# A change to a kernel

A Trainium2 kernel in raw Bass. Each change is traced through the code before it is run; then its result is given, and at the end why.

## The inputs

From the reference program:

~~~python
D_MODEL = 1024
BATCH = 1
SEQ = 128
DEPTH = 2
DEC_BATCH = 1
DEC_SEQ = 512
PAST_LEN = 128
GRID_W = 64
ATTN_WIDTH = 512
N_HEADS = 8
N_KV_HEADS = 2
HEAD_DIM = 64
GQA = N_HEADS // N_KV_HEADS
ROPE_THETA = 10000.0
ROT_PAIRS = HEAD_DIM // 4
Q_BLOCK = 128
SSM_WIDTH = 512
SSM_HEADS = 8
SSM_HEAD_DIM = 64
SSM_GROUPS = 2
SSM_STATE = 64
CONV_W = 5
CHUNK = 128
N_EXPERTS = 16
EC_FACTOR = 2
EXPERT_FF = 1024
EPS = 1e-6
MIX_WIDTH = ATTN_WIDTH + SSM_WIDTH
Q_DIM = N_HEADS * HEAD_DIM
KV_DIM = N_KV_HEADS * HEAD_DIM
BC_DIM = SSM_GROUPS * SSM_STATE
CONV_DIM = SSM_WIDTH + 2 * BC_DIM
IN_DIM = Q_DIM + 2 * KV_DIM + CONV_DIM + SSM_WIDTH + 2 * SSM_HEADS
SPLITS = (Q_DIM, Q_DIM + KV_DIM, Q_DIM + 2 * KV_DIM, Q_DIM + 2 * KV_DIM + CONV_DIM,
          Q_DIM + 2 * KV_DIM + CONV_DIM + SSM_WIDTH)
kernel_name = "hybrid_attn_ssd_ec_diffusion_step"
~~~

The reference program's inputs, by name, type and shape:

~~~text
x_prompt: float32 [1, 128, 1024]
x_sample: float32 [1, 512, 1024]
cache_k: float32 [1, 2, 128, 2, 64]
cache_v: float32 [1, 2, 128, 2, 64]
state_ssm: float32 [1, 2, 2, 8, 64, 64]
c: float32 [1, 1024]
c_ctx: float32 [1024]
norm1: float32 [2, 1024]
norm2: float32 [2, 1024]
ada_w: float32 [2, 1024, 6144]
ada_b: float32 [2, 6144]
w_in: float32 [2, 1024, 2064]
conv_w: float32 [2, 5, 768]
conv_b: float32 [2, 768]
q_norm: float32 [2, 64]
k_norm: float32 [2, 64]
A_log: float32 [2, 2, 8]
dt_bias: float32 [2, 2, 8]
d_skip: float32 [2, 8]
ssm_norm: float32 [2, 512]
w_out: float32 [2, 1024, 1024]
w_router: float32 [2, 1024, 16]
w_gate: float32 [2, 16, 1024, 1024]
w_up: float32 [2, 16, 1024, 1024]
w_down: float32 [2, 16, 1024, 1024]
~~~

## The kernel

This version passes the check below. Parts that the changes do not touch are left out, as marked.

~~~python
from contextlib import ExitStack
import numpy as np
import concourse.bass as bass
from concourse import mybir
F32 = mybir.dt.float32
F32R = mybir.dt.float32r
I32 = mybir.dt.int32
U32 = mybir.dt.uint32
ALU = mybir.AluOpType
ACT = mybir.ActivationFunctionType
AX = mybir.AxisListType
P = 128
D = 1024
KD = D // P
LAYERS = 2
CTX, LAT = 128, 512
TOK = CTX + LAT
NT = TOK // P
HD = 64
HEADS, KVH = 8, 2
GQ = HEADS // KVH
UN = 1 + GQ * LAT // P
XBC = 768
NC_ = XBC // P
# ... lines 25 to 31 left out
GRP = 32
CROW = 32
PAD = 3 * GRP
MAIN = 768
REST = 256
# ... lines 37 to 39 left out
R_ADAB, R_N1, R_N2, R_SN, R_CB, R_CW, R_C, VROWS = 0, 48, 56, 64, 68, 74, 104, 120
B_QN, B_KN, B_AL, B_DTB, B_SK, BCOLS = 0, 64, 128, 144, 160, 168
SETS = ((0, 0, CTX), (1, CTX, LAT))
CW = 132
CL = CW + LAT
XL = CL + 4
def conv_cols(t):
    a = 0 if t == 0 else CW + (t - 1) * P
    return slice(a, a + P)
def build(nc, x_prompt, x_sample, cache_k, cache_v, state, vrows, bparams, rope, ada_first, ada_rest, w_in, w_out,
          w_router, w_exp, x_res, new_k, new_v, new_h):
    ctx = ExitStack()
    with ctx:
        def sb(name, shape, dt=F32):
            return ctx.enter_context(nc.sbuf_tensor(name, shape, dt))
        xn_dram = nc.dram_tensor("normed_rows", (TOK, D), F32, kind="Internal").ap()
        arena = sb("arena", [P, KD * IN_DIM + KD * D])
        RA = sb("RA", [P, NT * D])
# ... lines 58 to 63 left out
        vp = sb("vp", [P, VROWS])
        bp = sb("bp", [P, BCOLS])
        mod = sb("mod", [P, 48, 2])
        amp1 = sb("amp1", [P, KD, 2])
# ... lines 68 to 102 left out
        RC = tb("RC", [P, NT * D])
        RD = tb("RD", [P, NT * 256])
        RE = tb("RE", [P, NC_ * XL])
        RF = tb("RF", [P, NC_ * CL])
# ... lines 107 to 109 left out
        ada1 = sb("ada1", [P, KD, 2 * D])
        PS = ctx.enter_context(nc.psum_tensor("PS", [P, 8 * 512], F32))
        def bank(b, n=512):
            return PS[:, b * 512:b * 512 + n]
        x_t = RA[:, :].rearrange("p (t d) -> p t d", t=NT)
        cat = x_t
# ... lines 116 to 120 left out
        xin = RE[:, :].rearrange("p (c s) -> p c s", c=NC_)
# ... lines 122 to 125 left out
        g1b = RE[:, 0:2 * D].rearrange("p (s d) -> p s d", s=2)
        junk = RE[:, 2 * D:3 * D]
        optmp = RF[:, 0:D]
        mrows = RF[:, 2520:3032]
# ... lines 130 to 150 left out
        xg = RA[0:SLOT, 0:D]
        ys = RA[0:SLOT, D:2 * D]
        hid = RA[:, 2 * D:2 * D + MAIN]
        g2r = RA[0:SLOT, 3 * D:4 * D]
        g2x = RA[96:P, 3 * D:3 * D + 2 * REST].rearrange("p (s c) -> p s c", s=2)
        wa = RE[0:CROW + EXP, 0:LAT]
        wb = RE[0:CROW + EXP, LAT:2 * LAT]
        topv = RE[0:CROW + EXP, 2 * LAT:2 * LAT + CAP_L]
# ... lines 159 to 167 left out
            def at(self, l, n):
                return l * (self.per * self.unit) + (n * self.unit + self.one)
        class Chain:
# ... lines 171 to 175 left out
            def link(self, ins):
                self.n += 1
                ins.then_inc(self.sem, 1)
                self.eng.wait_ge(self.sem, self.rnd * self.per + self.n)
# ... lines 180 to 199 left out
        ada_used = Signal("ada_used", 1)
        ada2_used = Signal("ada2_used", KD)
        rows0 = Signal("rows0", 1)
        rows_act = Signal("rows_act", 1)
        rows_dve = Signal("rows_dve", 1)
        mod_ps = Signal("mod_ps", 1)
# ... lines 206 to 210 left out
        mod_rdy = Signal("mod_rdy", 1)
        ss_rdy = Signal("ss_rdy", 15)
        u_rdy = Signal("u_rdy", 15)
        rstd_rdy = Signal("rstd_rdy", 15)
        xn_rdy = Signal("xn_rdy", 15)
# ... lines 216 to 220 left out
        pads = Signal("pads", 1)
# ... lines 222 to 326 left out
        def _(sp):
# ... lines 328 to 350 left out
            for l in range(LAYERS):
# ... lines 352 to 380 left out
                if l == 0:
                    sp.dma_start(x_res[0:CTX, :], x_prompt).then_inc(x_copied, 16)
                    sp.dma_start(x_res[CTX:TOK, :], x_sample).then_inc(x_copied, 16)
# ... lines 384 to 388 left out
                                 w_exp[bass.ds(E, 1), j * P:(j + 1) * P, :].rearrange("a p n -> (a p) n")
                                 ).then_inc(ew_in[j].sem, 16)
                def gate_up_parts(E):
                    for j in range(4):
                        sp.wait_ge(gu_used.sem, 4 * E + (j - 3))
                        expert_part(E, j)
                def down_parts(E):
                    for j in range(2):
                        sp.wait_ge(dn_used.sem, 2 * E + j)
                        expert_part(E, 4 + j)
                for j in range(6):
                    if j == 0:
                        sp.wait_ge(ip_ps.sem, ip_ps.at(l, 27))
                    elif j == 1:
                        sp.wait_ge(o_ps.sem, o_ps.at(l, GQ + 1))
                    elif j == 4:
                        sp.wait_ge(op_ps.sem, op_ps.at(l, NT))
                    expert_part(l * EXP, j)
                gate_up_parts(l * EXP + 1)
                with sp.Fori(1, EXP - 1) as e:
                    gate_up_parts(l * EXP + e + 1)
                    down_parts(l * EXP + e)
                if l + 1 < LAYERS:
                    sp.wait_ge(stored.sem, stored.at(l, 2 * NT))
                    sp.wait_ge(col_rdy.sem, col_rdy.at(l, 1))
                    vectors(l + 1)
                    first_modulation(l + 1)
                    caches(l + 1)
                down_parts(l * EXP + EXP - 1)
            sp.wait_ge(x_copied, 32)
            sp.wait_ge(stored.sem, stored.at(LAYERS, 0))
            sp.wait_ge(kv_out.sem, kv_out.at(LAYERS, 0))
            sp.wait_ge(h_out.sem, h_out.at(LAYERS, 0))
            sp.wait_ge(landed.sem, landed.at(LAYERS, 0))
        @block.tensor
        def _(pe):
            mm = nc.tensor.matmul
            def transpose_groups(l):
                for g in range(10):
                    if g >= 8:
                        s = (tg_dve, tg_act)[g % 2]
# ... lines 430 to 437 stand in the diff
                pe.wait_ge(tg_dve.sem, tg_dve.at(l, (TG_DVE[1:] + (13,))[use]))
                pe.wait_ge(tg_act.sem, tg_act.at(l, (TG_ACT[1:] + (12,))[use]))
            def tokens_in(l, e):
                n = l * (EXP + 1) + e
                pe.wait_ge(gathered.sem, n * 16 + 16)
                for k in range(8):
                    o = (6 + k // 4) * 512 + (k % 4) * SLOT
                    last = nc.tensor.transpose(PS[:, o:o + SLOT], xg[:, k * P:(k + 1) * P], ident[0:SLOT, 0:SLOT])
                last.then_inc(xT_ps.sem, 1)
            def gate_up(l, e, E):
                pe.wait_ge(xe_rdy.sem, l * (EXP + 1) + (e + 1))
                for k in range(KD):
                    if k % 2 == 0:
                        pe.wait_ge(ew_in[k // 2].sem, E * 16 + 16)
                    w = gate_up_weights(k)
                    for c in range(3):
                        for q in range(4):
                            grp, col_ = (q, c) if q < 3 else (c, 3)
                            last = mm(PS[GRP * q:GRP * (q + 1), c * 512:(c + 1) * 512], xe[:, k, GRP * grp:GRP * (grp + 1)],
                                      w[:, col_, :], start=(k == 0), stop=(k == KD - 1), skip_group_check=True)
                    if k % 2:
                        last.then_inc(gu_used.sem, 1)
            def hidden(E):
                pe.wait_ge(hm_rdy.sem, 3 * E + 3)
                for j in range(6):
                    o = 2560 + j * P if j < 4 else (6 + j - 4) * 512 + 384
                    last = nc.tensor.transpose(PS[:, o:o + P], hid[:, j * P:(j + 1) * P], ident[:, :])
                last.then_inc(ht_ps.sem, 1)
            def down(E):
                pe.wait_ge(ys_rdy.sem, E + 1)
                pe.wait_ge(hd_rdy.sem, E + 1)
                for k in range(KD):
                    if k % 4 == 0:
                        pe.wait_ge(ew_in[4 + k // 4].sem, E * 16 + 16)
                    w = down_weights(k)
                    flags = dict(stop=(k == KD - 1), skip_group_check=True)
                    first = k == 0
                    tok = lambda grp: hdT[:, k, GRP * grp:GRP * (grp + 1)]
                    for q in range(3):
                        mm(PS[GRP * q:GRP * (q + 1), 1536:2048], tok(q), w[:, 0:512], start=first, **flags)
                    for grp in range(2):
                        mm(PS[96:P, 1536 + grp * REST:1536 + (grp + 1) * REST], tok(grp), w[:, MAIN:D],
# ... lines 480 to 482 left out
                    last = mm(PS[96:P, 2048:2304], tok(2), w[:, MAIN:D], start=first, **flags)
# ... lines 484 to 487 left out
            for l in range(LAYERS):
                pe.wait_ge(vec_in.sem, vec_in.at(l, 2))
                nc.tensor.transpose(bank(0, VROWS), vr[0:VROWS, :], ident[0:VROWS, 0:VROWS]).then_inc(vec_ps.sem, 1)
# ... lines 491 to 499 left out
                last.then_inc(ada_used.sem, 1)
                pe.wait_ge(rows_act.sem, rows_act.at(l, 1))
                pe.wait_ge(rows_dve.sem, rows_dve.at(l, 1))
                for i in range(4):
                    last = nc.tensor.transpose(PS[:, 2048 + i * P:2048 + (i + 1) * P], mrows[:, i * P:(i + 1) * P], ident[:, :])
                last.then_inc(mod_ps.sem, 1)
                pe.wait_ge(mod_rdy.sem, mod_rdy.at(l, 1))
# ... lines 507 to 689 left out
                def qk(u):
# ... lines 691 to 698 left out
                    else:
                        for o, n_, k0 in ((0, LAT, 2 * P), (LAT, P, P)):
# ... lines 701 to 705 left out
                def turn(u, g):
# ... lines 707 to 713 left out
                    if g and u:
                        for h in range(KVH):
                            last = nc.tensor.transpose(PS[:, 3072 + h * P:3072 + (h + 1) * P], probs[:, u % 2, h, LAT:LAT + P], ident[:, :])
# ... lines 717 to 760 left out
                for s in range(2):
                    for j in range(KD):
                        o = (s * KD + j) * P
                        last = nc.tensor.transpose(PS[:, o:o + P], mod[:, 16 + j, s:s + 1].to_broadcast([P, P]), ident[:, :])
                last.then_inc(g1_ps.sem, 1)
                values(GQ - 1, (0, 1, 2, 3, 4))
                for g in range(5):
# ... lines 768 to 771 left out
                    b = bank((4, 5, 6, 0, 1)[g])
                    for i in range(4):
                        t, j = (1 + i, 4 + g) if g < 4 else (0, 4 + i)
                        if g == 0 or (g == 4 and i == 0):
                            pe.wait_ge(xn_rdy.sem, xn_rdy.at(l, NT + t + 1))
# ... lines 777 to 782 left out
                def normed_tile(t):
                    pe.wait_ge(xn_rdy.sem, xn_rdy.at(l, 2 * NT + t + 1))
# ... lines 785 to 787 left out
                    for j in range(KD):
                        o = (4 + 2 * (t % 2)) * 512 + j * P
                        last = nc.tensor.transpose(PS[:, o:o + P], x_t[:, t, j * P:(j + 1) * P], ident[:, :])
                    last.then_inc(tg_ps.sem, 1)
                for t in range(NT):
                    if t >= 2:
                        pe.wait_ge(op_ev.sem, op_ev.at(l, t - 1))
                    for hlf in range(2):
                        for k in range(KD):
                            o = (t % 2) * 1024 + hlf * 512
                            w = KD * IN_DIM + k * D + hlf * 512
# ... lines 799 to 807 left out
                for k in range(0, KD, 4):
                    for o, n_, s0 in ((0, LAT, CTX), (LAT, CTX, 0)):
# ... lines 810 to 814 left out
                for t in range(NT):
                    a = (t - 1) * P if t else LAT
                    last = nc.tensor.transpose(PS[:, 1024 + t * P:1024 + (t + 1) * P], lgT[:, a:a + P], ident[:, :])
                last.then_inc(lgt_ps.sem, 1)
                for s in range(2):
                    for j in range(KD):
                        o = 2048 + (s * KD + j) * P
                        last = nc.tensor.transpose(PS[:, o:o + P], mod[:, 40 + j, s:s + 1].to_broadcast([P, P]), ident[:, :])
# ... lines 823 to 849 left out
        def _(act):
# ... lines 851 to 855 left out
            def move_groups(l, amp, shift):
                for g in range(1, 10, 2):
                    act.wait_ge(tg_ps.sem, tg_ps.at(l, g + 1))
                    b = bank(g % 8)
                    if g >= 2:
                        last = put(hT[:, g - 2, CTX:TOK], b, amp(g - 2, 1), shift(g - 2, 1))
                    else:
                        for i in range(4):
                            last = put(hT[:, 4 + i, 0:CTX], b[:, i * P:(i + 1) * P], amp(4 + i, 0), shift(4 + i, 0))
                    last.then_inc(tg_act.sem, 1)
            def put(out, in_, a, s):
                if a is None:
                    return A(out, in_, ACT.Copy)
                if s is None:
                    return A(out, in_, ACT.Copy, scale=a)
                return A(out, in_, ACT.Identity, scale=a, bias=s)
            def shifted(l, t):
                act.wait_ge(tg_ps.sem, tg_ps.at(l, TG_PS[2] + t + 1))
                for j in range(4, KD):
                    o = (4 + 2 * (t % 2)) * 512 + j * P
                    last = put(hT[:, j, t * P:(t + 1) * P], PS[:, o:o + P], amp2[:, j, min(t, 1):min(t, 1) + 1],
                               mod[:, 24 + j, min(t, 1):min(t, 1) + 1])
                last.then_inc(tg_act.sem, 1)
            def silu_gate(E):
                act.wait_ge(gu_used.sem, 4 * E + 4)
                A(hid[0:PAD, 0:512], PS[0:PAD, 0:512], ACT.Silu).then_inc(sg_rdy.sem, 1)
                A(hid[0:PAD, 512:MAIN], PS[0:PAD, 1024:1024 + REST], ACT.Silu).then_inc(sg_rdy.sem, 1)
                A(hid[PAD:P, :].rearrange("p (g c) -> p g c", g=3),
                  PS[PAD:P, 0:1536].rearrange("p (g c) -> p g c", g=3)[:, :, 0:REST], ACT.Silu).then_inc(sg_rdy.sem, 1)
            def hidden_in(E):
                act.wait_ge(ht_ps.sem, E + 1)
                low = bank(5).rearrange("p (j s) -> p j s", j=4)
                high = PS[:, 3072:4096].rearrange("p (j s) -> p j s", j=2)[:, :, 384:512]
                A(hdT[:, 0:4, :], low[:, :, 0:PAD], ACT.Copy)
                A(hdT[:, 4:6, :], high[:, :, 0:PAD], ACT.Copy)
                for g in range(2):
                    A(hdT[:, 6:8, GRP * g:GRP * (g + 1)], low[:, 2 * g:2 * g + 2, PAD:P], ACT.Copy)
                A(hdT[:, 6:8, 2 * GRP:PAD], high[:, :, PAD:P], ACT.Copy).then_inc(hd_rdy.sem, 1)
            for l in range(LAYERS):
                if l:
                    act.wait_ge(landed.sem, landed.at(l, 0))
                src = (x_res[0:CTX, :], x_res[CTX:TOK, :]) if l else (x_prompt, x_sample)
                act.dma_start(x_t[:, 0, :], src[0]).then_inc(x_in.sem, 16)
                act.dma_start(x_t[:, 1:NT, :], src[1].rearrange("(t p) d -> p t d", p=P)).then_inc(x_in.sem, 16)
                act.wait_ge(vp_rdy.sem, vp_rdy.at(l, 1))
# ... lines 901 to 914 stand in the diff
                n = 0
                def evac(out, in_):
                    nonlocal n
                    act.wait_ge(ip_ps.sem, ip_ps.at(l, n + 1))
                    A(out, in_, ACT.Copy).then_inc(ip_ev.sem, 1)
                    n += 1
                def conv_silu(c):
                    act.wait_ge(conv_rdy.sem, conv_rdy.at(l, c + 1))
                    A(cv[:, c, :], cv[:, c, :], ACT.Silu).then_inc(xs_rdy.sem, 1)
                for c in range(NC_):
                    evac(xin[:, c, CW + 2:CW + 2 + LAT], bank(place(n)))
                    evac(xin[:, c, 2:2 + CTX], bank(place(n), CTX))
                    act.wait_ge(ip_ev.sem, ip_ev.at(l, n))
                    A(cv[:, c, :], xin[:, c, 0:CL], ACT.Identity, scale=vp[:, R_CW + c:R_CW + c + 1],
                      bias=vp[:, R_CB + c:R_CB + c + 1]).then_inc(tap0.sem, 1)
                    if c:
                        conv_silu(c - 1)
                def keys_evac(t):
                    nonlocal n
                    b = bank(place(n))
                    act.wait_ge(ip_ps.sem, ip_ps.at(l, n + 1))
                    A(kv_t[:, t, :], b[:, 0:256], ACT.Copy)
                    A(dtr[:, t, :], b[:, 256:272], ACT.Copy).then_inc(ip_ev.sem, 1)
                    n += 1
                def queries_evac(t):
                    evac(q_t[:, t, :].rearrange("p (m g d) -> p g m d", m=GQ, g=KVH),
                         bank(place(n)).rearrange("p (g m d) -> p g m d", g=KVH, m=GQ))
                def tokens_evac(t):
                    act.wait_ge(tok_ps.sem, tok_ps.at(l, t + 1))
                    A(tokx[:, t, :], PS[:, 2048:2688], ACT.Copy).then_inc(tok_ev.sem, 1)
                def clamped(t, r):
                    act.wait_ge(seg_ps.sem, seg_ps.at(l, 2 * t + r + 1))
                    if t >= 2:
                        act.wait_ge(yd_ps.sem, yd_ps.at(l, 2 * (t - 2) + r + 1))
                    for h in range(8):
                        o = 1024 + h * P
                        last = A(EW[t % 2][:, r, h * P:(h + 1) * P], PS[:, o:o + P], ACT.Relu, scale=-1.0, bias=cs[:, r, t, h:h + 1])
                    last.then_inc(c_rdy.sem, 1)
                def decays(t):
                    for r in range(2):
                        act.wait_ge(c_rdy.sem, c_rdy.at(l, 2 * t + r + 1))
# ... lines 956 to 969 left out
                for q in (0, 1):
                    last = A(mrows2[32 * q:32 * q + 2, :, :], PS[32 * q:32 * q + 2, 3072:4096].rearrange("p (b c) -> p b c", b=2), ACT.Copy)
# ... lines 972 to 991 left out
                for t in range(NT):
                    if t == 0:
                        act.wait_ge(hf_ps.sem, hf_ps.at(l, 1))
                        act.wait_ge(h0_ps.sem, h0_ps.at(l, 1))
                        A(hst[:, :, :, :].rearrange("p r m c -> p (r m c)"), bank(6), ACT.Copy).then_inc(hf_ev.sem, 1)
# ... lines 997 to 1000 left out
                    A(z_t[:, t, :], bank(place(n)), ACT.Silu).then_inc(ip_ev.sem, 1)
# ... lines 1002 to 1020 left out
                A(kT, PS[:, 0:768], ACT.Copy).then_inc(qkT_act.sem, 1)
                for t in (3, 4):
                    act.wait_ge(qkT_ps.sem, qkT_ps.at(l, t + 2))
                    A(qT[:, :, t * P:(t + 1) * P], bank(2 + t).rearrange("p (m s) -> p m s", m=GQ), ACT.Copy).then_inc(qkT_act.sem, 1)
# ... lines 1025 to 1028 left out
                def unnormed(n):
# ... lines 1030 to 1032 left out
                    A(o_sb, bank(7), ACT.Copy).then_inc(o_cp.sem, 1)
                for u in range(UN):
# ... lines 1035 to 1039 left out
                    for g in range(KVH):
# ... lines 1041 to 1047 left out
                        else:
                            last = A(probs[:, u % 2, g, :], PS[:, g * 1024:g * 1024 + LAT + P], ACT.Exp,
# ... lines 1050 to 1053 left out
                A(g1b[:, 0, :], PS[:, 0:1024], ACT.Copy)
                A(g1b[:, 1, :], PS[:, 1024:2048], ACT.Copy).then_inc(g1_rdy.sem, 1)
                unnormed(GQ)
                for g in (1, 3):
                    act.wait_ge(tg_ps.sem, tg_ps.at(l, TG_PS[1] + g + 1))
                    A(hT[:, 4 + g, CTX:TOK], bank((4, 5, 6, 0, 1)[g]), ACT.Copy, scale=vp[:, R_SN + g:R_SN + g + 1]).then_inc(tg_act.sem, 1)
                for t in range(NT):
# ... lines 1061 to 1065 left out
                    act.wait_ge(xn_rdy.sem, xn_rdy.at(l, 2 * NT + t + 1))
                    act.dma_start(xn_dram[t * P:(t + 1) * P, :], x_t[:, t, :]).then_inc(stored.sem, 16)
                shifted(l, NT - 1)
                act.wait_ge(lg_ps.sem, lg_ps.at(l, 1))
                A(lgT, PS[:, 0:TOK], ACT.Copy).then_inc(lg_cp.sem, 1)
# ... lines 1071 to 1074 left out
                A(g2r[0:CAP_L, :], PS[0:CAP_L, 3072:4096], ACT.Copy)
                for st in range(2):
                    A(g2x[:, st, :], PS[PAD:P, 3072 - 1024 * st + MAIN:3072 - 1024 * st + D], ACT.Copy)
                A(g2r[CAP_L:SLOT, :], PS[CAP_L:SLOT, 2048:3072], ACT.Copy).then_inc(g2_rdy.sem, 1)
# ... lines 1079 to 1085 left out
        def _(dve):
# ... lines 1087 to 1090 left out
            link = chain.link
            def also(sig, ins, l, n):
                ins.then_inc(sig.sem, 1)
                dve.wait_ge(sig.sem, sig.at(l, n))
            def mean_eps(l, use, t, width):
                i = use * NT + t
                dve.wait_ge(ss_rdy.sem, ss_rdy.at(l, i + 1))
                V.tensor_scalar(rs[:, use, t:t + 1], ss[:, use, t:t + 1], 1.0 / width, EPS, ALU.mult, ALU.add).then_inc(u_rdy.sem, 1)
            def normed(l, use, t, out, src):
                i = use * NT + t
                dve.wait_ge(rstd_rdy.sem, rstd_rdy.at(l, i + 1))
                V.tensor_scalar(out, src, rs[:, use, t:t + 1], None, ALU.mult).then_inc(xn_rdy.sem, 1)
            def move_groups(l, amp, shift):
                for g in range(0, 10, 2):
                    dve.wait_ge(tg_ps.sem, tg_ps.at(l, g + 1))
                    b = bank(g % 8)
                    if g >= 2:
                        last = put(hT[:, g - 2, CTX:TOK], b, amp(g - 2, 1), shift(g - 2, 1))
                    else:
                        for i in range(4):
                            last = put(hT[:, i, 0:CTX], b[:, i * P:(i + 1) * P], amp(i, 0), shift(i, 0))
                    last.then_inc(tg_dve.sem, 1)
            def put(out, in_, a, s):
# ... lines 1114 to 1117 left out
                return V.tensor_scalar(out, in_, a, s, ALU.mult, ALU.add)
            def column(ch, l, e, i, out, sig):
                ins = V.tensor_scalar(out, col[:, i, bass.ds(e, 1)] if not isinstance(e, int) else col[:, i, e:e + 1],
                                      1.0, None, ALU.mult)
                if sig:
                    ins.then_inc(sig.sem, 1)
            def tokens_in(ch, l, e):
                n = l * (EXP + 1) + e
                dve.wait_ge(xT_ps.sem, n + 1)
                for i, (m, op) in enumerate(((amp2[:, :, :], ALU.mult), (mod[:, 24:32, :], ALU.add))):
                    for st, a, w in ((1, 0, CAP_L), (0, CAP_L, CAP_C)):
                        v = m[:, :, st:st + 1].rearrange("p (b j) s -> p b j s", b=2).broadcast_to([P, 2, 4, w])
                        rows = xT_view[:, :, :, a:a + w]
                        out = xe[:, :, a:a + w].rearrange("p (b j) s -> p b j s", b=2) if i else rows
                        ins = V.tensor_tensor(out, rows, v, op)
                    if i == 0:
                        ch.link(ins)
                ins.then_inc(xe_rdy.sem, 1)
            def times_up(E):
                rest = PS[PAD:P, 0:1536].rearrange("p (g c) -> p g c", g=3)[:, :, REST:512]
                hrest = hid[PAD:P, :].rearrange("p (g c) -> p g c", g=3)
                for i, (h_, up) in enumerate(((hid[0:PAD, 0:512], PS[0:PAD, 512:1024]),
                                              (hid[0:PAD, 512:MAIN], PS[0:PAD, 1024 + REST:1536]), (hrest, rest))):
                    dve.wait_ge(sg_rdy.sem, 3 * E + (i + 1))
                    V.tensor_tensor(h_, h_, up, ALU.mult).then_inc(hm_rdy.sem, 1)
            def rows_out(l, e, E):
                dve.wait_ge(landed.sem, E + 1)
                column(None, l, e, 1, idx_s[:, :], None)
                V.tensor_scalar(gcur[:, :].unsqueeze(2), gall[:, :, e:e + 1] if isinstance(e, int) else gall[:, :, bass.ds(e, 1)],
                                1.0, None, ALU.mult).then_inc(idxs_rdy.sem, 1)
                dve.wait_ge(idxs_rdy.sem, E + 1)
                dve.wait_ge(dn_used.sem, 2 * E + 3)
                V.scalar_tensor_tensor(ys[:, 0:MAIN], PS[0:SLOT, 1536:1536 + MAIN], gcur[0:SLOT, 0:1], g2r[:, 0:MAIN],
                                       ALU.mult, ALU.mult)
                for g, n in enumerate((GRP, GRP, CAP_C)):
                    o = 1536 + g * REST
                    ins = V.scalar_tensor_tensor(ys[GRP * g:GRP * g + n, MAIN:D], PS[PAD:PAD + n, o:o + REST], gcur[PAD:PAD + n, g:g + 1],
                                                 g2x[0:n, g // 2, :], ALU.mult, ALU.mult)
                ins.then_inc(ys_rdy.sem, 1)
            for sem in primes:
                V.memset(hold[:, :], 0.0).then_inc(sem, 1)
                dve.wait_ge(sem, 1)
            V.memset(ones[:, :], 1.0).then_inc(dve_consts, 1)
            V.memset(mhalf[:, :], -0.5).then_inc(dve_consts, 1)
            V.memset(top[:, :, :], 0.0).then_inc(dve_consts, 1)
            V.memset(gall[:, :, :], 0.0)
            V.memset(col[:, :, EXP:EXP + 2], 0.0).then_inc(dve_consts, 1)
            dve.wait_ge(dve_consts, 4)
            dve.wait_ge(pool_consts, 5)
            for l in range(LAYERS):
                chain.start(l)
# ... lines 1169 to 1194 stand in the diff
                    for w in range(1, CONV_W):
                        r_ = R_CW + w * NC_ + c
                        ins = V.scalar_tensor_tensor(cv[:, c, :], xin[:, c, w:w + CL], vp[:, r_:r_ + 1], cv[:, c, :], ALU.mult, ALU.add)
                        if w < CONV_W - 1:
                            link(ins)
                    ins.then_inc(conv_rdy.sem, 1)
                dve.wait_ge(ip_ev.sem, ip_ev.at(l, 17))
                link(V.tensor_tensor(dtr[:, :, :], dtr[:, :, :], bp[:, B_DTB:B_DTB + 16].unsqueeze(1).broadcast_to([P, NT, 16]), ALU.add))
                link(V.tensor_scalar(dts[:, :, :], dtr[:, :, :], -1.0, None, ALU.mult))
                also(dt_abs, V.tensor_tensor(dts[:, :, :], dts[:, :, :], dtr[:, :, :], ALU.max), l, 1)
                dve.wait_ge(ks_rdy.sem, ks_rdy.at(l, 1))
                link(V.tensor_reduce(hs[:, :, 8:10], ksq.rearrange("p t (h d) -> p t h d", h=KVH), AX.X, ALU.add))
                V.tensor_scalar(hs[:, :, 8:10], hs[:, :, 8:10], 1.0 / HD, EPS, ALU.mult, ALU.add).then_inc(ku_rdy.sem, 1)
                dve.wait_ge(dt_e.sem, dt_e.at(l, 1))
                link(V.tensor_scalar(dts[:, :, :], dte[:, :, :], 2.0, None, ALU.add))
                link(V.reciprocal(dts[:, :, :], dts[:, :, :]))
                link(V.tensor_tensor(dts[:, :, :], dts[:, :, :], dte[:, :, :], ALU.mult))
                link(V.tensor_tensor(dte[:, :, :], dts[:, :, :], dts[:, :, :], ALU.mult))
                link(V.tensor_scalar(dt_[:, :, :], dte[:, :, :], 1.0 / 15, None, ALU.mult))
                for d in (13, 11, 9, 7, 5, 3):
                    link(V.scalar_tensor_tensor(dt_[:, :, :], dt_[:, :, :], 1.0 / d, dte[:, :, :], ALU.add, ALU.mult))
                link(V.scalar_tensor_tensor(dt_[:, :, :], dt_[:, :, :], 1.0, dts[:, :, :], ALU.add, ALU.mult))
                link(V.tensor_scalar(dtr[:, :, :], dtr[:, :, :], 0.0, None, ALU.max))
                link(V.scalar_tensor_tensor(dt_[:, :, :], dt_[:, :, :], 2.0, dtr[:, :, :], ALU.mult, ALU.add))
                V.scalar_tensor_tensor(adt[:, :, :], dt_[:, :, :], -1.0, negA[:, :].unsqueeze(1).broadcast_to([P, NT, 16]),
                                       ALU.mult, ALU.mult).then_inc(a_rdy.sem, 1)
                dve.wait_ge(rows0_2.sem, rows0_2.at(l, 1))
                dve.wait_ge(ada2_used.sem, ada2_used.at(l, KD))
                for q in (2, 3):
                    ins = V.tensor_copy(mrows2[32 * q:32 * q + 2, :, :], PS[32 * q:32 * q + 2, 3072:4096].rearrange("p (b c) -> p b c", b=2))
                ins.then_inc(rows_dve2.sem, 1)
                dve.wait_ge(rope_in, 16)
                dve.wait_ge(kr_rdy.sem, kr_rdy.at(l, 1))
                k4 = kv_t[:, :, 0:P].rearrange("p t (h d) -> p t h d", h=KVH)
                link(V.tensor_scalar(bp[:, B_QN:B_QN + HD], bp[:, B_QN:B_QN + HD], HD ** -0.5, None, ALU.mult))
                for h in range(KVH):
                    kh = k4[:, :, h, :]
                    link(V.tensor_tensor(kh, kh, hs[:, :, 8 + h:9 + h].broadcast_to([P, NT, HD]), ALU.mult))
                    link(V.tensor_tensor(kh, kh, bp[:, B_KN:B_KN + HD].unsqueeze(1).broadcast_to([P, NT, HD]), ALU.mult))
                    lo, hi = kh[:, :, 0:32], kh[:, :, 32:64]
                    co, si = ropes[:, :, 0:32], ropes[:, :, 32:64]
# ... lines 1236 to 1238 left out
                    link(V.tensor_tensor(ktmp[3], lo, si, ALU.mult))
                    V.tensor_tensor(lo, ktmp[0], ktmp[1], ALU.subtract)
                    ins = V.tensor_tensor(hi, ktmp[2], ktmp[3], ALU.add)
                    if h == KVH - 1:
                        ins.then_inc(k_rdy.sem, 1)
                dve.wait_ge(cs_ps.sem, cs_ps.at(l, 1))
                link(V.tensor_copy(cs[:, :, :, :].rearrange("p a t h -> p (a t h)"), PS[:, 1024:1184]))
# ... lines 1246 to 1248 left out
                also(hp_rdy, V.tensor_copy(hprev[:, 0, :, :].rearrange("p r c -> p (r c)"), bank(3)), l, 1)
# ... lines 1250 to 1257 left out
                def head_sums(t):
                    dve.wait_ge(qs_rdy.sem, qs_rdy.at(l, t + 1))
                    link(V.tensor_reduce(hs[:, t, 0:8], qsq[t % 2].rearrange("p (h d) -> p h d", d=HD), AX.X, ALU.add))
                    V.tensor_scalar(hs[:, t, 0:8], hs[:, t, 0:8], 1.0 / HD, EPS, ALU.mult, ALU.add).then_inc(qu_rdy.sem, 1)
                def head_norms(t):
                    dve.wait_ge(qr_rdy.sem, qr_rdy.at(l, t + 1))
                    qh = q_t[:, t, :].rearrange("p (h d) -> p h d", h=HEADS)
                    link(V.tensor_tensor(qh, qh, hs[:, t, 0:8].unsqueeze(2).broadcast_to([P, 8, HD]), ALU.mult))
                    link(V.tensor_tensor(qh, qh, bp[:, B_QN:B_QN + HD].unsqueeze(1).broadcast_to([P, 8, HD]), ALU.mult))
                    lo, hi = qh[:, :, 0:32], qh[:, :, 32:64]
                    co = ropes[:, t, 0:32].unsqueeze(1).broadcast_to([P, 8, 32])
                    si = ropes[:, t, 32:64].unsqueeze(1).broadcast_to([P, 8, 32])
# ... lines 1270 to 1272 left out
                    link(V.tensor_tensor(qtmp[3], lo, si, ALU.mult))
                    V.tensor_tensor(lo, qtmp[0], qtmp[1], ALU.subtract)
                    V.tensor_tensor(hi, qtmp[2], qtmp[3], ALU.add).then_inc(q_rdy.sem, 1)
                head_sums(0)
                dve.wait_ge(mod_ps2.sem, mod_ps2.at(l, 1))
                modulation(1, bank(6))
                link(modulation(2, bank(7)))
                also(mod_rdy2, V.scalar_tensor_tensor(amp2[:, :, :], mod[:, 32:40, :], 1.0,
                                                      vp[:, R_N2:R_N2 + 8].unsqueeze(2).broadcast_to([P, 8, 2]), ALU.add, ALU.mult), l, 1)
                def masked(t):
                    dve.wait_ge(G_ps.sem, G_ps.at(l, 2 * t + 2))
                    for r in range(2):
                        G2 = bank(5, 256).rearrange("p (g c) -> p g c", g=2)
                        ins = V.tensor_tensor(Gm[t % 2][:, r, :, :], G2, (upto, since)[r][:, :].unsqueeze(1).broadcast_to([P, 2, P]), ALU.mult)
                    also(gm_rdy, ins, l, t + 1)
                def weights(t):
                    for r in range(2):
                        dve.wait_ge(e_rdy.sem, e_rdy.at(l, 2 * t + r + 1))
                        for g in range(2):
                            e_ = EW[t % 2][:, r, g * 512:(g + 1) * 512].rearrange("p (h i) -> p h i", h=GQ)
                            ins = V.tensor_tensor(e_, e_, Gm[t % 2][:, r, g, :].unsqueeze(1).broadcast_to([P, GQ, P]), ALU.mult)
                        ins.then_inc(w_rdy.sem, 1)
                masked(0)
                weights(0)
                for s in range(4):
                    dve.wait_ge(S_ps.sem, S_ps.at(l, s + 1))
                    if s == 0:
                        V.tensor_copy(hctx.rearrange("p r c -> p (r c)"), bank(4)).then_inc(h_rdy.sem, 1)
                        continue
                    dcy = cds[:, s - 1, :, :].rearrange("p r h -> p (r h)").unsqueeze(2).broadcast_to([P, 8, HD])
                    old = hprev[:, s - 1, :, :].rearrange("p r (h c) -> p (r h) c", c=HD)
                    new = hprev[:, s, :, :].rearrange("p r (h c) -> p (r h) c", c=HD)
                    link(V.tensor_tensor(new, old, dcy, ALU.mult))
                    also(h_rdy, V.tensor_tensor(new, new, bank(4 + s).rearrange("p (h c) -> p h c", c=HD), ALU.add), l, s + 1)
                def tile_out(t):
                    y = cat[:, t, 512:1024]
                    dve.wait_ge(skip_rdy.sem, skip_rdy.at(l, t + 1))
                    if t:
                        dve.wait_ge(y_ps.sem, y_ps.at(l, t))
                        for r in range(2):
                            off = PS[:, 3072:4096].rearrange("p (g r c) -> p g r c", g=2, r=2)[:, :, r, :].rearrange("p g (h c) -> p g h c", c=HD)
                            ins = V.tensor_tensor(ytmp2[:, r, :].rearrange("p (g h c) -> p g h c", g=2, c=HD), off,
                                                  ecs[:, r, t, :].rearrange("p (g h) -> p g h", g=2).unsqueeze(3).broadcast_to([P, 2, GQ, HD]), ALU.mult)
                        also(off_ev, ins, l, t)
                        link(V.tensor_tensor(ytmp2[:, 0, :], ytmp2[:, 0, :], ytmp2[:, 1, :], ALU.add))
                        link(V.tensor_tensor(ytmp2[:, 0, :], ytmp2[:, 0, :], xskip[:, t % 2, :], ALU.add))
                    dve.wait_ge(yd_ps.sem, yd_ps.at(l, 2 * t + 2))
                    also(yd_ev, V.tensor_tensor(y, bank(4), ytmp2[:, 0, :] if t else xskip[:, 0, :], ALU.add), l, t + 1)
# ... lines 1321 to 1333 left out
                for t in range(NT):
                    mean_eps(l, 1, t, 512)
                for t in range(3):
                    dve.wait_ge(qkT_ps.sem, qkT_ps.at(l, t + 2))
                    V.tensor_copy(qT[:, :, t * P:(t + 1) * P], bank(2 + t).rearrange("p (m s) -> p m s", m=GQ)).then_inc(qkT_dve.sem, 1)
                def turned(u, g):
# ... lines 1340 to 1343 left out
                    if u == 0:
                        last = V.tensor_copy(pTc[:, g, :], bank(4 + g))
                    else:
                        q_ = slice((t - 1) * P, t * P)
                        last = V.tensor_copy(pT[:, m % 2, g, 0:4, q_], bank(4 + g).rearrange("p (k s) -> p k s", k=4))
# ... lines 1349 to 1356 left out
                def attended(n):
                    dve.wait_ge(r_ps.sem, r_ps.at(l, n + 1))
                    out = hT[:, 0:GQ, 0:P] if n == 0 else hT[:, n - 1, CTX:TOK]
                    shape = (lambda a: a.rearrange("p (m s) -> p m s", m=GQ)) if n == 0 else (lambda a: a)
                    V.tensor_tensor(out, shape(bank(7)), shape(o_sb), ALU.mult).then_inc(o_ev.sem, 1)
                for u in range(UN + 1):
                    if u:
                        turned(u - 1, 0)
                    if u < UN:
                        t, m = unit(u)
                        dve.wait_ge(s_ps.sem, s_ps.at(l, u + 1))
                        for g in range(KVH):
                            if u == 0:
                                ins = V.tensor_reduce(nmax[:, 0, :, g:g + 1], PS[:, g * 1024:g * 1024 + 512].rearrange("p (m s) -> p m s", m=GQ),
                                                      AX.X, ALU.max, negate=True)
                            else:
                                ins = V.tensor_reduce(nmax[:, t, m, g:g + 1], PS[:, g * 1024:g * 1024 + LAT + P], AX.X, ALU.max, negate=True)
                            ins.then_inc(max_rdy.sem, 1)
# ... lines 1375 to 1382 left out
                    if 4 <= u <= 8:
                        normed(l, 1, u - 4, cat[:, u - 4, 512:1024], cat[:, u - 4, 512:1024])
                for g in (0, 2, 4):
                    dve.wait_ge(tg_ps.sem, tg_ps.at(l, TG_PS[1] + g + 1))
                    b = bank((4, 5, 6, 0, 1)[g])
                    if g < 4:
                        ins = V.tensor_scalar(hT[:, 4 + g, CTX:TOK], b, vp[:, R_SN + g:R_SN + g + 1], None, ALU.mult)
                    else:
                        for i in range(4):
                            ins = V.tensor_scalar(hT[:, 4 + i, 0:CTX], b[:, i * P:(i + 1) * P], vp[:, R_SN + i:R_SN + i + 1], None, ALU.mult)
                    ins.then_inc(tg_dve.sem, 1)
# ... lines 1394 to 1396 left out
                def shifted(t):
                    dve.wait_ge(tg_ps.sem, tg_ps.at(l, TG_PS[2] + t + 1))
                    st = min(t, 1)
                    for j in range(4):
                        o = (4 + 2 * (t % 2)) * 512 + j * P
                        ins = V.tensor_scalar(hT[:, j, t * P:(t + 1) * P], PS[:, o:o + P], amp2[:, j, st:st + 1], mod[:, 24 + j, st:st + 1],
                                              ALU.mult, ALU.add)
                    ins.then_inc(tg_dve.sem, 1)
                for t in range(NT):
                    dve.wait_ge(op_ps.sem, op_ps.at(l, t + 1))
                    also(op_ev, V.tensor_tensor(optmp, PS[:, (t % 2) * 1024:(t % 2) * 1024 + 1024], g1b[:, 1 if t else 0, :], ALU.mult), l, t + 1)
                    also(x2_rdy, V.tensor_tensor(xr[:, t, :], xr[:, t, :], optmp, ALU.add), l, t + 1)
                    if t:
                        shifted(t - 1)
                    mean_eps(l, 2, t, D)
                    normed(l, 2, t, x_t[:, t, :], xr[:, t, :])
# ... lines 1413 to 1417 left out
                wide = am[:, :].unsqueeze(2).broadcast_to([P, NT, EXP])
                link(V.tensor_reduce(aff[:, :, :], lg, AX.X, ALU.add))
                link(V.tensor_reduce(am[:, :], aff[:, :, :], AX.X, ALU.max))
                V.tensor_tensor(aff[:, :, :], aff[:, :, :], wide, ALU.subtract).then_inc(lg_sub.sem, 1)
                dve.wait_ge(lg_e.sem, lg_e.at(l, 1))
                link(V.tensor_reduce(am[:, :], aff[:, :, :], AX.X, ALU.add))
                link(V.reciprocal(am[:, :], am[:, :]))
                V.tensor_tensor(aff[:, :, :], aff[:, :, :], wide, ALU.mult).then_inc(aff_rdy.sem, 1)
                dve.wait_ge(affT_ps.sem, affT_ps.at(l, 1))
                V.tensor_copy(wa[0:EXP, :], PS[0:EXP, CTX:TOK])
                link(V.tensor_copy(wa[CROW:CROW + EXP, 0:CTX], PS[0:EXP, 0:CTX]))
                V.memset(hold[:, :], 0.0)
                cur, nxt = wa, wb
                for i in range(CAP_L // 8):
                    o = slice(8 * i, 8 * i + 8)
                    link(V.max(topv[:, o], cur))
                    V.memset(hold[:, :], 0.0)
                    if i + 1 < CAP_L // 8:
                        ins = V.match_replace(nxt, topv[:, o], cur, -1.0)
                        V.max_index(topu[:, o], topv[:, o], cur)
                        link(ins)
                        V.memset(hold[:, :], 0.0)
                    else:
                        link(V.max_index(topu[:, o], topv[:, o], cur))
                        V.memset(hold[:, :], 0.0)
                    cur, nxt = nxt, cur
                for st, rows, a, n in ((1, 0, 0, CAP_L), (0, CROW, CAP_L, CAP_C)):
                    V.tensor_copy(top[0:EXP, 0, a:a + n], topv[rows:rows + EXP, 0:n])
                    ins = V.tensor_scalar(top[0:EXP, 1, a:a + n], topu[rows:rows + EXP, 0:n], float(CTX * st), None, ALU.add)
                ins.then_inc(top_rdy.sem, 1)
# ... lines 1448 to 1452 left out
                also(col_rdy, V.tensor_copy(col[:, :, 0:EXP], PS[0:SLOT, 1024:1280].rearrange("p (i e) -> p i e", i=2)[:, :, 0:EXP]), l, 1)
# ... lines 1454 to 1472 left out
        def _(pool):
            G = nc.gpsimd
            TT = G.tensor_tensor
            def hold_here(before):
                pool.wait_ge(held.sem, before)
                TT(pgate[:, 0:1], pgate[:, 0:1], pgate[:, 0:1], ALU.add).then_inc(held.sem, 1)
# ... lines 1479 to 1496 left out
            def scatter(E, before):
                pool.wait_ge(ys_rdy.sem, E + 2)
                hold_here(before)
                G.indirect_dma_start(out=x_res[:, :], out_offset=bass.IndirectOffsetOnAxis(ap=idx_s[:, 0:1], axis=0),
                                     in_=ys, in_offset=None, compute_op=ALU.add).then_inc(scattered.sem, 16)
            def land(E):
                pool.wait_ge(scattered.sem, E * 16 + 16)
                pool.wait_ge(landed.sem, E + 1)
                TT(pgate[:, 1:2], pgate[:, 1:2], pgate[:, 1:2], ALU.add).then_inc(landed.sem, 1)
            for l in range(LAYERS):
# ... lines 1507 to 1524 left out
                def scaled_inputs(t):
                    for r in range(2):
                        if t >= 2:
                            pool.wait_ge(yd_ps.sem, yd_ps.at(l, 2 * (t - 2) + r + 1))
                        TT(byhead(xdt[t % 2][:, r, :]), byhead(tokx[:, t, 0:512]),
                           dt_[:, t, r * 8:(r + 1) * 8].unsqueeze(2).broadcast_to([P, 8, HD]), ALU.mult).then_inc(xdt_rdy.sem, 1)
                    if t >= 2:
                        pool.wait_ge(yd_ev.sem, yd_ev.at(l, t - 1))
                    TT(byhead(xskip[:, t % 2, :]), byhead(tokx[:, t, 0:512]),
                       bp[:, B_SK:B_SK + 8].unsqueeze(2).broadcast_to([P, 8, HD]), ALU.mult).then_inc(skip_rdy.sem, 1)
# ... lines 1535 to 1538 left out
                for s in range(4):
                    for r, t in ((0, F_STEP[s]), (1, B_STEP[s])):
                        last = TT(byhead(xw[s][:, r * 512:(r + 1) * 512]), byhead(tokx[:, t, 0:512]),
                                  wend[:, r, t, :].unsqueeze(2).broadcast_to([P, 8, HD]), ALU.mult)
# ... lines 1543 to 1580 left out
def rope_table():
    t = np.arange(LAT)
# ... lines 1583 to 1587 left out
    tab[CTX:, 0:32] = np.cos(ang)
    tab[CTX:, 32:64] = np.sin(ang)
    return np.ascontiguousarray(tab.reshape(NT, P, 64).transpose(1, 0, 2))
def by_pairs(w_out):
    heads = w_out[:, 0:HEADS * HD].reshape(LAYERS, KVH, GQ, HD, D).transpose(0, 2, 1, 3, 4).reshape(LAYERS, HEADS * HD, D)
# ... lines 1593 to 1598 left out
def expert_slabs(w_gate, w_up, w_down):
# ... lines 1600 to 1602 left out
    d = w_down.reshape(n, 2, 4, P, D).transpose(0, 1, 3, 2, 4).reshape(n, 2, P, 4096)
    gu = np.concatenate([g[..., 0:512], u[..., 0:512], g[..., 512:MAIN], u[..., 512:MAIN], g[..., MAIN:], u[..., MAIN:]], axis=-1)
    return np.concatenate([gu.reshape(n, 4, P, 4096), d], axis=1).reshape(n, 6 * P, 4096)
def kernel(**inputs):
# ... lines 1607 to 1610 left out
    both = lambda v: np.broadcast_to(v.reshape(1, 8, P), (L, 8, P))
    arrays = {
        "x_prompt": a["x_prompt"].reshape(CTX, D),
        "x_sample": a["x_sample"].reshape(LAT, D),
# ... lines 1615 to 1624 left out
        "ada_first": a["ada_w"][..., 0:2 * D], "ada_rest": a["ada_w"][..., 2 * D:], "w_in": input_groups(a["w_in"]), "w_out": by_pairs(a["w_out"]), "w_router": a["w_router"],
# ... lines 1626 to 1628 left out
    outs = {"x_res": (TOK, D), "new_k": (L, P, P), "new_v": (L, P, P), "new_h": (L, 2, HEADS, HD, HD)}
# ... lines 1630 to 1635 left out
    return (x[0:CTX].reshape(1, CTX, D), x[CTX:TOK].reshape(1, LAT, D),
            np.asarray(r["new_k"]).reshape(1, L, CTX, KVH, HD), np.asarray(r["new_v"]).reshape(1, L, CTX, KVH, HD),
            np.asarray(r["new_h"]).reshape(1, L, 2, HEADS, HD, HD))
~~~

## The check

Each version is built for the chip and then run in the instruction-level simulator with its race detector on. The run must end, and the outputs must be finite and agree with the reference within bounds. A version can fail by a data race, a semaphore race, a deadlock, NaN or inf, wrong values, a read of memory that it has not written, or a refusal by the build. The simulator fills memory that was never written with NaN and refuses most reads of bytes that still belong to an earlier tile. The race detector takes semaphore waits and drains, with what follows from them, as order. Queue order serves between TensorE's matmuls and transposes, except in the row-tile case below; on another engine it does not order a compute instruction's write after an earlier compute instruction's read, whatever the distance. It also counts as data races, when nothing orders them, two engines on one PSUM bank and 32-partition quadrant, reads included; two matmuls from different row tiles of one tiling mode into one bank and quadrant; and two Pool instructions in which different Q7 cores both read or both write the same 16 partitions, the cores being counted from each operand's start partition. A wait on an engine's compute instruction covers its earlier compute instructions. Most reads of SBUF or PSUM bytes last written under another tensor's name are refused, padding included.

## Change 1, to the kernel above

~~~diff
--- before.py
+++ after.py
@@ -430,8 +430,8 @@
                         pe.wait_ge(s.sem, s.at(l, 1))
                     for i in range(4):
                         t, j = (0, 4 * g + i) if g < 2 else (1 + i, g - 2)
-                        if g == 0 or g == 2:
-                            pe.wait_ge(xn_rdy.sem, xn_rdy.at(l, t + 1))
+                        if i == 0 and g in (0, 2):
+                            pe.wait_ge(xn_rdy.sem, xn_rdy.at(l, NT if g else 1))
                         last = nc.tensor.transpose(bank(g % 8)[:, i * P:(i + 1) * P], x_t[:, t, j * P:(j + 1) * P], ident[:, :])
                     last.then_inc(tg_ps.sem, 1)
             def transposed(l, use):
@@ -901,14 +901,19 @@
                 if l == 0:
                     A(silc[:, :, :].rearrange("p k s -> p s k"), vp[:, R_C:R_C + 16].rearrange("p (s k) -> p s k", s=2),
                       ACT.Silu).then_inc(silc_rdy.sem, 1)
+                def rows_copied():
+                    act.wait_ge(ada_used.sem, ada_used.at(l, 1))
+                    act.wait_ge(rows0.sem, rows0.at(l, 1))
+                    for q in (0, 1):
+                        last = A(mrows[32 * q:32 * q + 2, :], PS[32 * q:32 * q + 2, 512:1024], ACT.Copy)
+                    last.then_inc(rows_act.sem, 1)
+                if l:
+                    rows_copied()
                 act.wait_ge(x_in.sem, x_in.at(l, 2))
                 for t in range(NT):
                     squares(l, 0, t, x_t[:, t, :], PS[:, 1024:2048])
-                act.wait_ge(ada_used.sem, ada_used.at(l, 1))
-                act.wait_ge(rows0.sem, rows0.at(l, 1))
-                for q in (0, 1):
-                    last = A(mrows[32 * q:32 * q + 2, :], PS[32 * q:32 * q + 2, 512:1024], ACT.Copy)
-                last.then_inc(rows_act.sem, 1)
+                if l == 0:
+                    rows_copied()
                 act.wait_ge(mod_rdy.sem, mod_rdy.at(l, 1))
                 move_groups(l, lambda j, s: amp1[:, j, s:s + 1], lambda j, s: mod[:, j, s:s + 1])
                 act.wait_ge(pads.sem, pads.at(l, 1))
@@ -1169,26 +1174,37 @@
                 dve.wait_ge(vec_ps.sem, vec_ps.at(l, 1))
                 also(vp_rdy, V.tensor_copy(vp[:, :], bank(0, VROWS)), l, 1)
                 V.memset(mrows, 0.0).then_inc(rows0.sem, 1)
-                for t in range(NT):
-                    mean_eps(l, 0, t, D)
-                for t in range(NT):
-                    normed(l, 0, t, x_t[:, t, :], x_t[:, t, :])
-                dve.wait_ge(ada_used.sem, ada_used.at(l, 1))
-                dve.wait_ge(rows0.sem, rows0.at(l, 1))
-                for q in (2, 3):
-                    ins = V.tensor_copy(mrows[32 * q:32 * q + 2, :], PS[32 * q:32 * q + 2, 512:1024])
-                ins.then_inc(rows_dve.sem, 1)
-                V.memset(xin[:, :, 0:2], 0.0)
-                V.memset(xin[:, :, 2 + CTX:CW + 2], 0.0)
-                V.memset(xin[:, :, CW + 2 + LAT:XL], 0.0).then_inc(pads.sem, 1)
+                def rows_copied():
+                    dve.wait_ge(ada_used.sem, ada_used.at(l, 1))
+                    dve.wait_ge(rows0.sem, rows0.at(l, 1))
+                    for q in (2, 3):
+                        ins = V.tensor_copy(mrows[32 * q:32 * q + 2, :], PS[32 * q:32 * q + 2, 512:1024])
+                    ins.then_inc(rows_dve.sem, 1)
                 def modulation(b, place):
                     src = place.rearrange("p (i q c) -> p q i c", i=4, q=4)[:, :, :, 0:2]
                     return V.tensor_tensor(mod[:, 16 * b:16 * b + 16, :].rearrange("p (q i) s -> p q i s", q=4), src,
                                            vp[:, 16 * b:16 * b + 16].rearrange("p (q i) -> p q i", q=4).unsqueeze(3).broadcast_to([P, 4, 4, 2]), ALU.add)
-                dve.wait_ge(mod_ps.sem, mod_ps.at(l, 1))
-                link(modulation(0, bank(4)))
-                also(mod_rdy, V.scalar_tensor_tensor(amp1[:, :, :], mod[:, 8:16, :], 1.0,
-                                                     vp[:, R_N1:R_N1 + 8].unsqueeze(2).broadcast_to([P, 8, 2]), ALU.add, ALU.mult), l, 1)
+                def first_rows():
+                    rows_copied()
+                    dve.wait_ge(mod_ps.sem, mod_ps.at(l, 1))
+                    link(modulation(0, bank(4)))
+                    also(mod_rdy, V.scalar_tensor_tensor(amp1[:, :, :], mod[:, 8:16, :], 1.0,
+                                                         vp[:, R_N1:R_N1 + 8].unsqueeze(2).broadcast_to([P, 8, 2]), ALU.add, ALU.mult), l, 1)
+                def pads_cleared():
+                    V.memset(xin[:, :, 0:2], 0.0)
+                    V.memset(xin[:, :, 2 + CTX:CW + 2], 0.0)
+                    V.memset(xin[:, :, CW + 2 + LAT:XL], 0.0).then_inc(pads.sem, 1)
+                if l:
+                    first_rows()
+                    pads_cleared()
+                mean_eps(l, 0, 0, D)
+                for t in range(NT):
+                    if t + 1 < NT:
+                        mean_eps(l, 0, t + 1, D)
+                    normed(l, 0, t, x_t[:, t, :], x_t[:, t, :])
+                if l == 0:
+                    first_rows()
+                    pads_cleared()
                 move_groups(l, lambda j, s: amp1[:, j, s:s + 1], lambda j, s: mod[:, j, s:s + 1])
                 for c in range(NC_):
                     dve.wait_ge(tap0.sem, tap0.at(l, c + 1))
~~~

### Trace

1. Inventory, in the diff's order.
- PE `transpose_groups`: the wait on `xn_rdy` runs only at `i == 0`, to 1 for g=0 and to NT=5 for g=2. It touches banks 0 to 7 and `x_t`.
- ACT: the copy of bank 1 quadrants 0 and 1 into `mrows` becomes `rows_copied`. It runs before `x_in` and `squares` when l=1, and after them when l=0. Semaphores are `ada_used`, `rows0`, `rows_act`.
- DVE: the copy of quadrants 2 and 3, `modulation(0)` on bank 4, `amp1` and the `pads` memsets become functions. For l=1 they run before the norm loop, and for l=0 after it.
- DVE norm loop: `mean_eps(t+1)` now runs just before `normed(t)`. Semaphores are `ss_rdy`, `u_rdy`, `rstd_rdy`, `xn_rdy`.

2. PE waits, by hand. g=0: t=0 for all four i, one wait `xn_rdy` ≥ 15l+1. g=1: still t=0, with j 4 to 7, covered by the same value. g=2: t=1+i gives tiles 1 to 4, and one wait to 15l+5 stands before tile 1. The old code waited 2, 3, 4, 5. All five `normed` writes are therefore complete before tiles 1 to 4 are read. For g=8 and 9, t=1..4 again and the `tg_dve`/`tg_act` waits remain. No transpose reads an un-normed tile.

3. Does a group collide with `squares(l, 0, t, x_t[:, t, :], PS[:, 1024:2048])`, which writes banks 2 and 3 from ACT? Formerly every `mean_eps` preceded `normed(0)`, so `xn_rdy` 1 implied `ss_rdy` 5. Now `xn_rdy` 1 implies only `ss_rdy` 2, and in layer 1 `mod_rdy` is already up, so PE can transpose while ACT is squaring tiles 2 to 4. Groups 0 and 1 go to banks 0 and 1, not 2 and 3. Group 2 is the first on bank 2, and it waits `xn_rdy` 5. `normed(4)` follows `mean_eps(4)`, which waited `ss_rdy` 5, the last square. With the old wait of 2 at that place a bank conflict would be possible; the new `NT` closes it.

4. Other users of banks 0 and 1 when g=0 and g=1 start in layer 1. Bank 0 was read by `V.tensor_copy(vp[:, :], bank(0, VROWS))`, before `mod_rdy` on DVE. Bank 1 is read by ACT (`rows_act`) and DVE (`rows_dve`); PE waited both before `mod_ps`. During the two copies ACT holds partitions 0 to 33 (quadrants 0, 1) and DVE holds 64 to 97 (quadrants 2, 3), which are separate quadrants.

5. Deadlock in layer 1? ACT: `landed`, DMA issues, `vp_rdy`, then `ada_used` and `rows0`. DVE: `vec_ps`, vp copy, memset `rows0`, then `ada_used`, copy, `mod_ps`. PE: `vec_ps` transpose, ada matmuls, `ada_used`, `rows_act`, `rows_dve`, `mod_ps`, `mod_rdy`. None of the printed lines waits for squares or norms before `mod_ps`, so the chain runs PE, then ACT and DVE, then PE, then DVE. The PE lines between the first transpose and `ada_used` are left out. ACT then squares and DVE reaches `mean_eps(0)`. No cycle shows.

6. Deadlock in the new norm loop? DVE: ss 1, u 1; ss 2, u 2; rstd 1, xn 1; ss 3, u 3; rstd 2, xn 2; last trip t=4: rstd 5, xn 5. This hangs if rstd 1 waits for u 3 or later. The producer of `rstd_rdy` is left out. In use 2, `mean_eps(l, 2, t, D)` is followed directly by `normed(l, 2, t, ...)`, so that path yields each rstd from its own u. Use 0 shares the signal with 15 counts, one per tile. On DVE, u 1 precedes the wait for ss 2. Nothing printed suggests a batched rstd.

7. Bytes of the loop. `mean_eps(t+1)` writes `rs[:, 0, t+1]` and `normed(t)` reads `rs[:, 0, t]`, disjoint columns. `normed(t)` overwrites `x_t[:, t, :]` after `rstd_rdy` t+1, which follows `ss_rdy` t+1, thus after ACT's read of that tile. PE reads tile 0 while DVE writes tiles 1 to 4, which are different columns of RA.

8. ACT `rows_copied` before `x_in` in layer 1. Its write into `mrows` follows `rows0`, so the memset comes first. A preceding wait now gone is `x_in`; the copy needs nothing from x. `act.wait_ge(landed.sem, landed.at(l, 0))` still comes first.

9. DVE copy early in layer 1. It no longer follows layer 1's squares, hence not `landed` by that route. It writes `mrows`, which DVE already memset at this point before the change, and `rows0` orders the two. It reads bank 1 after `ada_used`. Safe.

10. `pads_cleared` moved ahead in layer 1. `xin` is RE, which `wa`, `wb`, `g1b` and perhaps unseen expert buffers share. Could a layer 0 reader still be live? It follows `mod_ps`. PE issued those transposes after `rows_act`, which ACT issued after `landed.at(1, 0)`, the end of every layer 0 expert. `mod_ps` also covers earlier PE work; `rows_dve`, waited by PE, covers earlier DVE reads, which matters because queue order alone does not order a DVE write after a DVE read. Between the pads and the conv, the squares write PSUM and the norms write RA, so the zeros survive.

11. Early writes of `mod[:, 0:16]` and `amp1` in layer 1. Expert code reads `mod[:, 24:32]` and `amp2`; the gate transposes read 16+ and 40+. Readers of columns 0 to 15 are layer 0's `move_groups` and its `amp1` instruction, long covered by `mod_ps`. `modulation(0, bank(4))` reads bank 4 after `mod_ps`; PE wrote it after `rows_dve`, which follows the last `rows_out` reads of bank 4. The `link` before `amp1` orders the read of `mod[:, 8:16]`.

12. Chain count and names. One `link` is in the moved part, so the per-layer total is unchanged and values rise in call order. `modulation` is still defined in the loop body before `modulation(1, bank(6))`. The closures are called in the same layer, so `l` is right. `chain.start(l)` precedes all of it.

13. ACT `move_groups` g=1 may now follow `tg_ps` 2 while DVE still norms in layer 1. It writes `hT`, which the old code also wrote while PE was still reading `x_t` tiles 1 to 4, so the two ranges must be separate. ACT has issued its squares by then and waits `mod_rdy` first.

14. Weighing. The riskiest new access is group 2 on bank 2 against the squares, closed by the wait for `NT`. Next are the early pads, closed through `mod_ps`, `rows_act` and `landed`. What stays open is the hidden rstd producer. The forecast is a pass.

Verdict before the run: it passes the check (chance of passing: 90 in 100).

### Result

The version passed the check. It also gave the right result on a Trainium2 chip.

## Why change 1 passed

A near version failed with a data race:

~~~text
PsumBankConflict: PSUM bank conflict (core 0): PE WRITE(PS) and the earlier Activation WRITE(PS) both use PSUM bank 2, partitions 0-31, and nothing orders them: the earlier instruction is Activation instruction #410 and engine PE is only synchronized with Activation instructions through #409.
Prior Instruction I-4635 : ACT Activation wait:S[ss_rdy]>=18 out=[dt.float32@PS_set+1024:[[4096, 128], [1, 1024]], dt.float32@ss_set+3:[[15, 128], [1, 1]]] in=[dt.float32@RA_set+3072:[[5120, 128], [1, 1024]], 0, 1, 0] func=ActivationFunctionType.Square  update:S[ss_rdy]++1
[cut]
~~~

From that version to this one:

~~~diff
--- before.py
+++ after.py
@@ -431,6 +431,6 @@
                     for i in range(4):
                         t, j = (0, 4 * g + i) if g < 2 else (1 + i, g - 2)
-                        if g == 0 or g == 2:
-                            pe.wait_ge(xn_rdy.sem, xn_rdy.at(l, t + 1))
+                        if i == 0 and g in (0, 2):
+                            pe.wait_ge(xn_rdy.sem, xn_rdy.at(l, NT if g else 1))
                         last = nc.tensor.transpose(bank(g % 8)[:, i * P:(i + 1) * P], x_t[:, t, j * P:(j + 1) * P], ident[:, :])
                     last.then_inc(tg_ps.sem, 1)
~~~

The place most likely to break is bank 2 in layer 1. ACT squares each tile into `PS[:, 1024:2048]`, banks 2 and 3, and PE group 2 is the first transpose group on bank 2.

DVE calls `mean_eps(l, 0, t + 1, D)` just before `normed(l, 0, t, ...)`. So `xn_rdy` at t+1 covers only t+2 squares, up to all five. `mod_rdy` is already up in layer 1, so it holds nothing back.

The near version waited `xn_rdy.at(l, t + 1)` with t=1 at the first transpose of group 2, which is two norms and hence three squares, tiles 0 to 2. Its message fits: PE is synchronized through Activation #409, and #410 is the square of tile 3 (`RA_set+3072`, `ss_set+3`), bank 2, partitions 0-31.

The passing version waits `xn_rdy.at(l, NT if g else 1)` at `i == 0`. For group 2 that is five norms. `normed` of tile 4 comes after DVE's wait in `mean_eps` for the fifth square, so every square precedes the write. Groups 0 and 1 use banks 0 and 1.

The rule, one bank and 32-partition quadrant for two engines only in order, is in the message and in the Trainium skill's PSUM page, which makes an overlap a hardware error. The near version on a chip: not run.

The trace in hindsight. The forecast was right. Step 3 decided it: it counted two squares behind `xn_rdy` 1, named group 2 as the first on bank 2, and foresaw the conflict under the old wait of 2, which is the near version's message. 

Left-out lines or guesses carried parts of step 5 (PE lines before `ada_used`), step 6 (the producer of `rstd_rdy`), step 10 (unseen users of RE) and step 13 (where `hT` lies). The pass settles these for the checker: no deadlock in the norm loop or the early row copies, and no race on the early pads. The chip run adds a right result there, without proving any single order.

To carry over. When a change interleaves waits that used to be gathered before a signal, recount what each value of that signal still implies for other engines. Check above all the first PE write to a PSUM bank that another engine uses as scratch.
